# A change to a kernel

A Trainium2 kernel in Tile. Each change is traced through the code before it is run; then its result is given, and at the end why.

## The inputs

From the reference program:

~~~python
D_MODEL = 1024
BATCH = 1
SEQ = 128
DEPTH = 2
DEC_BATCH = 1
DEC_SEQ = 512
PAST_LEN = 128
GRID_W = 64
HEAD_DIM = 64
A_HEADS = 8
A_DK = HEAD_DIM
A_DV = HEAD_DIM
A_W = A_HEADS * A_DV
CONV_K = 5
CHUNK = 64
B_HEADS = 8
B_KV = 2
C_HEADS = 8
C_KV = 2
WINDOW = 128
QBLOCK = 128
D_FF = 4 * D_MODEL
ROPE_THETA = 10000.0
EPS = 1e-6
IN_SIZES = (3 * A_W, A_W, 2 * A_HEADS, 2 * A_HEADS,
            B_HEADS * HEAD_DIM, B_KV * HEAD_DIM, B_KV * HEAD_DIM,
            C_HEADS * HEAD_DIM, C_KV * HEAD_DIM, C_KV * HEAD_DIM, 3 * D_MODEL)
IN_COLS = sum(IN_SIZES)
kernel_name = "hybrid_flow_prefix_gdn_gqa_swa"
~~~

The reference program's inputs, by name, type and shape:

~~~text
x_prompt: float32 [1, 128, 1024]
x_sample: float32 [1, 512, 1024]
cache_k_glob: float32 [1, 2, 128, 2, 64]
cache_v_glob: float32 [1, 2, 128, 2, 64]
cache_k_win: float32 [1, 2, 128, 2, 64]
cache_v_win: float32 [1, 2, 128, 2, 64]
state_delta: float32 [1, 2, 2, 8, 64, 64]
c: float32 [1, 1024]
c_ctx: float32 [1024]
w_mod: float32 [2, 1024, 6144]
b_mod: float32 [2, 6144]
ln1: float32 [2, 1024]
ln2: float32 [2, 1024]
w_in: float32 [2, 1024, 6688]
conv_qkv: float32 [2, 5, 1536]
a_log: float32 [2, 2, 8]
dt_bias: float32 [2, 2, 8]
a_norm: float32 [2, 64]
qk_norm: float32 [2, 4, 64]
sink: float32 [2, 8]
w_br_a: float32 [2, 512, 1024]
w_br_b: float32 [2, 512, 1024]
w_br_c: float32 [2, 512, 1024]
w_o: float32 [2, 1024, 1024]
w_ff1: float32 [2, 1024, 4096]
w_ff2: float32 [2, 4096, 1024]
~~~

## The kernel

This version passes the check below. Parts that the changes do not touch are left out, as marked.

~~~python
from contextlib import ExitStack
import numpy as np
import concourse.bass as bass
import concourse.tile as tile
from concourse import mybir
from concourse._compat import with_exitstack
F32 = mybir.dt.float32
F32R = mybir.dt.float32r
BF16 = mybir.dt.bfloat16
U32 = mybir.dt.uint32
AF = mybir.ActivationFunctionType
ALU = mybir.AluOpType
AX = mybir.AxisListType
P = 128
DM = 1024
NT = 640
NL = 512
HALF = 320
DEPTH = 2
DFF = 4096
KC = 8
EPS = 1e-6
NEG = -1e30
C_ID, C_TRF, C_TRB, C_ONE, C_T64, C_I64, C_SEL, C_QM = 0, 128, 256, 384, 512, 640, 704, 706
C_N = 708
M_GDN, M_BND, M_N = 0, 192, 448
R_ALOG, R_DT, R_QKN, R_SNK = 0, 16, 32, 288
R_N = 296
SLOT = (0, 1, 3, 4, 5)
S_CACHE = 2
A_LN = [2.0 / (2 * i + 1) for i in range(9)]
def bc(ap, axis, n):
    a = ap.unsqueeze(axis)
    shape = list(a.shape)
    shape[axis] = n
    return a.broadcast_to(shape)
@with_exitstack
def kernel_body(ctx: ExitStack, tc: tile.TileContext, d: dict, dbg: dict | None = None):
    nc = tc.nc
    PE, ACT, DVE, POOL = nc.tensor, nc.scalar, nc.vector, nc.gpsimd
    def pool(name, side="left", bufs=1):
        return tc.tile_pool(name=name, bufs=bufs, side=side, reuse_waits="tile")
    cp = ctx.enter_context(tc.tile_pool(name="cp", bufs=1))
    wp = ctx.enter_context(tc.tile_pool(name="wp", bufs=3))
    psum = {}
    def psum_phase(name, **tags):
        if psum:
            psum["stk"].close()
        psum["stk"] = ExitStack()
        psum["pool"] = psum["stk"].enter_context(
            tc.tile_pool(name=name, bufs=1, space=bass.MemoryType.PSUM, reuse_waits="tile"))
        psum["tags"] = tags
    ctx.callback(lambda: psum["stk"].close())
    dp = ctx.enter_context(tc.tile_pool(name="dp", bufs=1, space=bass.MemoryType.DRAM))
    def dump(name, ap):
        if dbg is not None and name in dbg:
            nc.sync.dma_start(out=dbg[name], in_=ap)
    def bank(shape, tag="m", dt=F32):
        return psum["pool"].tile(shape, dt, name=tag, tag=tag, bufs=psum["tags"][tag])
# ... lines 60 to 63 left out
    MUL, ADD, SUB = ALU.mult, ALU.add, ALU.subtract
    cst = cp.tile([P, C_N], F32, name="cst")
# ... lines 66 to 73 left out
    identb = cp.tile([P, P], BF16, name="identb")
    DVE.tensor_copy(identb, ident)
    mraw = wp.tile([P, M_N], F32, name="wraw", tag="wraw", bufs=3)
    nc.sync.dma_start(out=mraw, in_=d["msk"])
    mskb = cp.tile([P, 3, 64], BF16, name="mskb")
    DVE.tensor_copy(mskb, mraw[:, M_GDN:M_GDN + 192].rearrange("p (d i) -> p d i", d=3))
    bandb = cp.tile([P, 2, P], BF16, name="bandb")
    DVE.tensor_copy(bandb, mraw[:, M_BND:M_BND + 256].rearrange("p (d i) -> p d i", d=2))
    ones1 = cp.tile([P, 1], F32, name="ones1")
    DVE.memset(ones1, 1.0)
    mhalf = cp.tile([P, 16], F32, name="mhalf")
    DVE.memset(mhalf, -0.5)
    def low():
        return tc.high_priority(offset=-4000)
    def split(hi, lo, src, lo_eng=None):
        ACT.copy(hi, src)
        (lo_eng or DVE).tensor_tensor(out=lo, in0=src, in1=hi.bitcast(F32), op=SUB)
    def load_w(src, pl, bufs, lo_eng=None):
        n, c = src.shape[1], src.shape[2]
        raw = wp.tile([P, n, c], F32, name="wraw", tag="wraw", bufs=3)
        wh = pl.tile([P, n, c], F32R, name="wh", tag="wh", bufs=bufs)
        wl = pl.tile([P, n, c], F32R, name="wl", tag="wl", bufs=bufs)
        nc.sync.dma_start(out=raw, in_=src)
        split(wh, wl, raw, lo_eng or POOL)
        return wh, wl
    def mm3(ps, wh, wl, xh, xl, first, last):
        PE.matmul(ps, lhsT=wh, rhs=xh, start=first, stop=False)
        PE.matmul(ps, lhsT=wh, rhs=xl, start=False, stop=False)
        PE.matmul(ps, lhsT=wl, rhs=xh, start=False, stop=last)
    def wcols(w, n, a=0, b=P):
        return [w[0][:, k, a:b] for k in range(n)], [w[1][:, k, a:b] for k in range(n)]
    def gemm_fm(w, xh, xl, half, tag="gm"):
        wh, wl = w
        ps = bank([P, HALF], tag)
        s = slice(half * HALF, half * HALF + HALF)
        n = len(wh)
        for k in range(n):
            mm3(ps, wh[k], wl[k], xh[:, k, s], xl[:, k, s], k == 0, k == n - 1)
        return ps
    def powm(out, in_):
        ptt(out=out, in0=in_, in1=mhalf[:, :in_.shape[1]], op=ALU.pow)
    def tanh_half(out, in_):
        ACT.activation(out, in_, AF.Tanh, scale=0.5)
    cc = cp.tile([P, KC, 2], F32, name="cc")
    nc.sync.dma_start(out=cc, in_=d["cc"])
    cth = cp.tile([P, KC, 2], F32, name="cth")
    tanh_half(cth, cc)
    csil = cp.tile([P, KC, 32], F32, name="csil")
# ... lines 122 to 125 left out
    for l in range(DEPTH):
        L = {}
        L["mod"] = cp.tile([P, 48, 2], F32, name=f"mod{l}")
        L["A"] = cp.tile([P, 2, KC, 2], F32, name=f"A{l}")
        L["g1h"] = cp.tile([P, KC, 2], F32, name=f"g1h{l}")
        lay.append(L)
    def mod_unit(l, u):
        L = lay[l]
        ps = bank([P, P], "m")
        for k2 in range(4):
            raw = wp.tile([P, 2, 512], F32, name="wraw", tag="wraw", bufs=3)
# ... lines 137 to 141 left out
        sb = wp.tile([P, P], F32, name="modsb", tag="modsb", bufs=2)
# ... lines 143 to 154 left out
    SEGS = {0: [(0, HALF, 0)], 1: [(HALF, NL, 0), (NL, NT, 1)]}
    GRPS = {0: [(0, 128), (128, 256), (256, 320)], 1: [(320, 384), (384, 512), (512, 640)]}
    def norm(l, n, half, x, hh, hl, npool):
        L = lay[l]
        t0, t1 = half * HALF, half * HALF + HALF
        sh = L["mod"][:, (0 if n == 0 else 24):(8 if n == 0 else 32)]
        acc = npool.tile([P, HALF], F32, name="nacc", tag="nacc", bufs=2)
        for k in range(KC):
            if k == 0:
                ACT.activation(acc, x[:, k, t0:t1], AF.Square)
            else:
                sq = npool.tile([P, HALF], F32, name="nsq", tag="nsq", bufs=2)
# ... lines 167 to 169 left out
        var = npool.tile([P, 3], F32, name="nvar", tag="nvar", bufs=2)
# ... lines 171 to 175 left out
        rstd = npool.tile([P, 3], F32, name="nrstd", tag="nrstd", bufs=2)
# ... lines 177 to 181 left out
        for k in range(KC):
            tmp = npool.tile([P, HALF], F32, name="ntmp", tag="ntmp", bufs=3)
# ... lines 184 to 189 left out
    x_spill = dp.tile([P, KC, NT], F32, name="x_spill")
    a_spill = dp.tile([4, P, NT], F32, name="a_spill")
    t_spill = dp.tile([6, 5, P, 256], F32, name="t_spill")
    g_spill = dp.tile([24, P, NT], F32, name="g_spill")
    hp_ = ctx.enter_context(tc.tile_pool(name="hp", bufs=1, side="right"))
    xpool = ExitStack()
    xp = xpool.enter_context(pool("xp0", "right"))
    x = xp.tile([P, KC, NT], F32, name="x")
# ... lines 198 to 200 left out
    def load_params(l, names):
        shapes = {"b_mod": [P, 48], "ln": [P, 2, KC], "rows": [P, R_N], "conv": [P, 12, 5], "an": [P, 1]}
        for n in names:
            lay[l][n] = cp.tile(shapes[n], F32, name=f"{n}{l}", tag=n, bufs=1 if n == "rows" else 2)
            nc.sync.dma_start(out=lay[l][n], in_=d[n][l])
    psum_phase("ps_in", gm=2, m=4)
    for l in range(DEPTH):
        L = lay[l]
# ... lines 209 to 213 left out
        hh = hp_.tile([P, KC, NT], F32R, name="hh", tag="hh")
        hl = hp_.tile([P, KC, NT], F32R, name="hl", tag="hl")
# ... lines 216 to 225 left out
        def gemm_tm(pieces, t, ps):
            sl = slice(t * P, t * P + P)
            for k in range(KC):
                w = pieces[k // 4]
                PE.matmul(ps, lhsT=hh[:, k, sl], rhs=w[0][:, k % 4], start=(k == 0), stop=False)
                PE.matmul(ps, lhsT=hl[:, k, sl], rhs=w[0][:, k % 4], start=False, stop=False)
                PE.matmul(ps, lhsT=hh[:, k, sl], rhs=w[1][:, k % 4], start=False, stop=(k == KC - 1))
        WB, NG = 3, 8
        GB = dict(cb=2, fraw=2, fgt=2, tm=6, gss=2, grs=2, sv=4, Y=2, wm=5, bb=5, qe=5, op=5)
        psum_phase(f"ps_gd{l}", gm=2, s2=1, m=4)
        gd = ExitStack()
        gp = gd.enter_context(pool(f"gd{l}", "left"))
        def gtile(shape, tag, dt=F32):
            return gp.tile(shape, dt, name=tag, tag=tag, bufs=GB.get(tag, 1))
        def gdn_feat(hp):
            sk = gtile([P, 3, 642], "sk")
            for i in range(3):
                cb = gtile([P, 646], "cb")
                for a, b in ((0, 2), (514, 516), (644, 646)):
                    POOL.memset(cb[:, a:b], 0.0)
                w = wcols(load_w(d["w_fm"][l, hp * 3 + i], gp, WB), KC)
                for half in range(2):
                    ps = gemm_fm(w, hh, hl, half)
                    if half == 0:
                        ACT.copy(cb[:, 2:322], ps)
                    else:
                        ACT.copy(cb[:, 322:514], ps[:, 0:192])
                        ACT.copy(cb[:, 516:644], ps[:, 192:320])
                acc = sk[:, i]
                ci = (4 + hp, hp, 8 + hp)[i]
                ACT.mul(acc, cb[:, 0:642], L["conv"][:, ci, 0:1])
                for j in range(1, 5):
                    stt(out=acc, in0=cb[:, j:j + 642], scalar=L["conv"][:, ci, j:j + 1], in1=acc, op0=MUL, op1=ADD)
                th = gtile([P, 642], "so")
                tanh_half(th, acc)
                stt(out=acc, in0=th, scalar=1.0, in1=acc, op0=ADD, op1=MUL)
            return sk
        def tm_unit(blk):
            pieces = [load_w(d["w_tm"][l, blk, i], gp, WB) for i in range(2)]
            for t in range(5):
                ps = bank([P, 256], "gm")
                with low():
                    gemm_tm(pieces, t, ps)
                raw = gtile([P, 256], "fraw")
                ACT.copy(raw, ps)
                nc.sync.dma_start(out=t_spill[blk, t], in_=raw)
        def gate_unit(j):
            w = wcols(load_w(d["w_fm"][l, 16 + j], gp, WB), KC)
            gt = gtile([P, NT], "fgt")
            for half in range(2):
                s = slice(half * HALF, half * HALF + HALF)
                with low():
                    ps = gemm_fm(w, hh, hl, half)
                tanh_half(gt[:, s], ps)
            nc.sync.dma_start(out=g_spill[j], in_=gt)
# ... lines 281 to 283 left out
        if l == 0:
            mods = [(0.5, mod_unit, (i // 12, i % 12)) for i in range(4, 24)]
            step = len(units) / len(mods)
            for i, u in enumerate(mods):
                units.insert(i + int((i + 1) * step), u)
        total = sum(u[0] for u in units)
        credit = [0.0]
        def fill(share):
            credit[0] += share * total
            while units and credit[0] >= units[0][0] - 1e-6:
                n, f, a = units.pop(0)
                credit[0] -= n
                f(*a)
        sk0 = gdn_feat(0)
        ba = gtile([P, 5, 32], "ba")
        wba = load_w(d["w_ba"][l], gp, WB)
        for t in range(5):
            ps = bank([P, 32], "gm")
            sl = slice(t * P, t * P + P)
            for k in range(KC):
                PE.matmul(ps, lhsT=hh[:, k, sl], rhs=wba[0][:, k], start=(k == 0), stop=False)
                PE.matmul(ps, lhsT=hl[:, k, sl], rhs=wba[0][:, k], start=False, stop=False)
                PE.matmul(ps, lhsT=hh[:, k, sl], rhs=wba[1][:, k], start=False, stop=(k == KC - 1))
            ACT.copy(ba[:, t], ps)
        X = gtile([P, 2, 2, 5, 8], "ee")
        bar = ba.rearrange("p t (a d h) -> p a d t h", a=2, d=2)
        ts(out=X[:, 0], in0=bar[:, 0], scalar1=-1.0, scalar2=None, op0=MUL)
        dtr = row[:, R_DT:R_DT + 16].rearrange("p (d h) -> p d h", d=2)
        tt(out=X[:, 1], in0=bar[:, 1], in1=bc(dtr, 2, 5), op=ADD)
        Xf = X.rearrange("p a d t h -> p (a d t h)")
        sa, su, sz, s2 = (gtile([P, 160], n) for n in ("kgb", "qeg", "kq", "gi"))
        sp = gtile([P, 2, 2, 5, 8], "rm")
        spf = sp.rearrange("p a d t h -> p (a d t h)")
        ACT.activation(sa, Xf, AF.Abs)
        ACT.activation(su, sa, AF.Exp, scale=-1.0)
        ts(out=sa, in0=su, scalar1=2.0, scalar2=None, op0=ADD)
        DVE.reciprocal(out=sa, in_=sa)
        tt(out=sz, in0=su, in1=sa, op=MUL)
        tt(out=s2, in0=sz, in1=sz, op=MUL)
        ts(out=sa, in0=s2, scalar1=A_LN[8], scalar2=None, op0=MUL)
        for i in range(7, 0, -1):
            stt(out=sa, in0=sa, scalar=A_LN[i], in1=s2, op0=ADD, op1=MUL)
# ... lines 326 to 329 left out
        lnb = gtile([P, 2, 5, 8], "lnb")
        ts(out=lnb, in0=sp[:, 0], scalar1=-1.0, scalar2=None, op0=MUL)
        g = gtile([P, 2, 5, 8], "g")
        for dd in range(2):
# ... lines 334 to 337 left out
        for dd in range(2):
            gr = g[:, dd].rearrange("p t h -> p (t h)")
            PE.matmul(pgc[:, 0, dd], lhsT=tri[dd], rhs=gr, start=True, stop=True)
            PE.matmul(pgc[:, 1, dd], lhsT=onesc, rhs=gr, start=True, stop=True)
            for c in range(2):
                PE.matmul(gs[64 * dd:64 * dd + 64, c], lhsT=onesc[:, 64 * c:64 * c + 64], rhs=gr,
                          start=True, stop=True)
        gc = gtile([P, 2, 5, 8], "gc")
        DVE.tensor_copy(gc.rearrange("p d t h -> p d (t h)"), pgc[:, 0])
        c3 = gtile([P, 3, 5, 8], "c3")
        tt(out=c3[:, 0:2], in0=gc, in1=lnb, op=SUB)
        ts(out=c3[:, 2], in0=gc[:, 1], scalar1=-1.0, scalar2=None, op0=MUL)
        kbe = gtile([P, 2, 5, 8], "kbe")
        tt(out=kbe.rearrange("p d t h -> p d (t h)"), in0=pgc[:, 1],
# ... lines 352 to 358 left out
        for i in range(2):
            stt(out=neg[:, i], in0=nd, scalar=qmask[:, i:i + 1], in1=eg[:, 1], op0=MUL, op1=ADD)
        ts(out=neg, in0=neg, scalar1=-1.0, scalar2=None, op0=MUL)
        egs = gtile([P, 2, 5, 8], "egs")
        ACT.activation(egs.rearrange("p c t h -> p c (t h)"), gs, AF.Exp)
        stA = gtile([P, 8, 64], "stA")
        nc.sync.dma_start(out=stA, in_=d["state"][l])
        cnt = [0, 0]
        def gdn_prep(hp, t, sk, stg):
            off = t * P if t < 4 else 514
            h2 = slice(2 * hp, 2 * hp + 2)
            ptm = bank([P, 3, P], "m")
            for i in range(3):
                PE.transpose(ptm[:, i], sk[:, i, off:off + P], ident)
            tm = gtile([P, 3, 2, 64], "tm")
            sq = gtile([P, 4, 64], "gsq")
            kq4 = ptm[:, 0:2].rearrange("p a (h e) -> p (a h) e", h=2)
            ACT.activation(sq, kq4, AF.Square)
            ss = gtile([P, 4], "gss")
            DVE.tensor_reduce(out=ss, in_=sq, axis=AX.X, op=ADD)
            POOL.tensor_scalar(out=ss[:, 0:2], in0=ss[:, 0:2], scalar1=4 * EPS, scalar2=1.0, op0=ADD, op1=MUL)
            POOL.tensor_scalar(out=ss[:, 2:4], in0=ss[:, 2:4], scalar1=4 * EPS, scalar2=64.0, op0=ADD, op1=MUL)
            rs = gtile([P, 4], "grs")
            powm(rs, ss)
            tt(out=tm[:, 1:3].rearrange("p a h e -> p (a h) e"), in0=kq4, in1=bc(rs, 2, 64), op=MUL)
            ACT.mul(tm[:, 0].rearrange("p h e -> p (h e)"), ptm[:, 2], 0.5)
            pkq = bank([P, 2, P], "m")
            for i in range(2):
                PE.transpose(pkq[:, i], tm[:, 1 + i].rearrange("p h e -> p (h e)"), ident)
            kq = gtile([P, 2, P], "kq")
            ACT.copy(kq, pkq)
            rm = gtile([P, 3, 2, 64], "rm")
            lb = gtile([P, 2, 64], "rlb")
            ptt(out=rm[:, 0:2], in0=bc(g[:, :, t, h2], 3, 64), in1=bc(t64, 2, 2), op=MUL)
            ptt(out=lb, in0=bc(lnb[:, 1, t, h2], 2, 64), in1=bc(i64, 1, 2), op=MUL)
            ptt(out=rm[:, 2], in0=lb, in1=rm[:, 1], op=SUB)
            pgr = bank([P, 3, 2, 64], "m")
            PE.matmul(pgr, lhsT=onesc, rhs=rm, start=True, stop=False)
            PE.matmul(pgr, lhsT=identb, rhs=bc(mskb, 2, 2), start=False, stop=True)
            ee = gtile([P, 3, 2, 64], "ee")
            tt(out=ee, in0=pgr, in1=bc(c3[:, :, t, h2], 3, 64), op=SUB)
            ACT.activation(ee, ee, AF.Exp)
            pk = bank([P, 2, 512], "s2")
            for h in range(2):
                for c in range(2):
                    PE.matmul(pk[64 * c:64 * c + 64, h, 0:128], lhsT=kq[64 * h:64 * h + 64, 0, 64 * c:64 * c + 64],
                              rhs=kq[64 * h:64 * h + 64, :, 64 * c:64 * c + 64], start=True, stop=True)
            LB, AB = lbd[cnt[0] % NLB], abd[cnt[0] % NLB]
            cnt[0] += 1
            for q in range(4):
                s = slice(32 * q, 32 * q + 32)
                a, b = 32 * (q % 2), 32 * (1 - q % 2)
                so = slice(32 * (q ^ 1), 32 * (q ^ 1) + 32)
                tt(out=stg[s, 4 * t:4 * t + 4].rearrange("p (k h) i -> p k h i", k=2),
                   in0=bc(pk[s, :, a:a + 32], 1, 2), in1=ee[s, 0:3:2, :, a:a + 32], op=MUL)
                tt(out=LB[s, :, so], in0=pk[s, :, b:b + 32], in1=ee[s, q % 2, :, b:b + 32], op=MUL)
            for c in range(2):
                s = slice(64 * c, 64 * c + 64)
                tt(out=AB[s, :, s].rearrange("p (d h) i -> p d h i", d=2), in0=bc(pk[s, :, 64:128], 1, 2),
                   in1=ee[s, 0:2], op=MUL)
            return dict(tm=tm, LB=LB, AB=AB)
        def gdn_solve(stg):
            W = gtile([P, 32, 32], "sv")
            XX = gtile([P, 32, 32], "sv")
            tmp = gtile([P, 256], "stmp")
            DVE.transpose(out=W.rearrange("p i j -> p (i j)"), in_=stg.rearrange("p u i -> p i u"))
            POOL.memset(XX, 0.0)
            POOL.memset(XX.rearrange("p a b -> p (a b)")[:, 0:1024:33], 1.0)
            for s in range(31):
                n, m = 31 - s, s + 1
                tv = tmp[:, 0:n * m].rearrange("p (a b) -> p a b", a=n)
                tt(out=tv, in0=bc(W[:, s + 1:32, s], 2, m), in1=bc(XX[:, s, 0:m], 1, n), op=MUL)
                tt(out=XX[:, s + 1:32, 0:m], in0=XX[:, s + 1:32, 0:m], in1=tv, op=SUB)
            da = gtile([P, 32, 32], "sv")
            db = gtile([P, 32, 32], "sv")
            DVE.transpose(out=da.rearrange("p u r -> p r u"), in_=XX.rearrange("p r c -> p (r c)"))
            DVE.transpose(out=db.rearrange("p u c -> p c u"), in_=XX.rearrange("p r c -> p c r"))
            return da, db
        def gdn_post(hp, t, pr, da, db):
            i = cnt[1] % NBD
            cnt[1] += 1
            D1, D2 = dbd[2 * i], dbd[2 * i + 1]
            tm, LB, AB = pr["tm"], pr["LB"], pr["AB"]
            h2 = slice(2 * hp, 2 * hp + 2)
            for q in range(4):
                s = slice(32 * q, 32 * q + 32)
                fa, fb = da[s, 4 * t:4 * t + 2], db[s, 4 * t + 2:4 * t + 4]
                POOL.tensor_copy(D1[s, :, s], fb if q % 2 else fa)
                ACT.copy(D2[s, :, s], fa if q % 2 else fb)
            kgb = gtile([P, 2, 2, 64], "kgb")
            qeg = gtile([P, 2, 2, 64], "qeg")
            ptt(out=kgb, in0=bc(tm[:, 1], 1, 2), in1=bc(kbe[:, :, t, h2], 3, 64), op=MUL)
            ptt(out=qeg.rearrange("p h d e -> p d h e"), in0=bc(tm[:, 2], 1, 2), in1=bc(eg[:, :, t, h2], 3, 64), op=MUL)
            tt(out=tm[:, 2], in0=tm[:, 1], in1=bc(neg[:, 0, t, h2], 2, 64), op=MUL)
            tt(out=tm[:, 1], in0=tm[:, 1], in1=bc(neg[:, 1, t, h2], 2, 64), op=MUL)
            Y = gtile([P, 4, P], "Y")
            pz = bank([P, 2, P], "m")
            for h in range(2):
                PE.matmul(pz[:, h], lhsT=D1[:, h], rhs=tm[:, 0:3:2, h], start=True, stop=True)
            ACT.copy(Y.rearrange("p (d h) e -> p d (h e)", d=2), bc(pz.rearrange("p h e -> p (h e)"), 1, 2))
            pv = bank([P, 2, 2, 64], "m")
            for h in range(2):
                PE.matmul(pv[:, h], lhsT=LB[:, h], rhs=Y[:, h], start=True, stop=True)
            r2 = gtile([P, 2, 2, 64], "r2")
            tt(out=r2, in0=tm[:, 0:2].rearrange("p s h e -> p h s e"), in1=pv, op=SUB)
            py = bank([P, 2, P], "m")
            for h in range(2):
                PE.matmul(py[:, h], lhsT=D2[:, h], rhs=r2[:, h].rearrange("p s e -> p (s e)"), start=True, stop=True)
            for dd in range(2):
                DVE.copy_predicated(Y[:, 2 * dd:2 * dd + 2].rearrange("p h e -> p (h e)"),
                                    qmask[:, 1 - dd:2 - dd].bitcast(U32).broadcast_to([P, 256]),
                                    py.rearrange("p h e -> p (h e)"))
            def yv(u):
                return Y[:, u, 0:64]
            def yw(u):
                return Y[:, u, 64:128]
            wm = gtile([P, 2, 2, 64], "wm")
            bb = gtile([P, 2, 2, 64], "bb")
            gi = gtile([P, 2, 2, 64], "gi")
            ptt(out=gi, in0=bc(egs[:, :, t, h2], 3, 64), in1=bc(bc(i64, 1, 2), 1, 2), op=MUL)
            for c in range(2):
                s = slice(64 * c, 64 * c + 64)
                pwb = bank([P, 2, 2, 64], "m")
                for h in range(2):
                    for dd in range(2):
                        u = dd * 2 + h
                        o = slice(64 * dd, 64 * dd + 64)
                        PE.matmul(pwb[o, 0, h], lhsT=yw(u)[s], rhs=kgb[s, dd, h], start=True, stop=True)
                    for dd in range(2):
                        u = dd * 2 + h
                        o = slice(64 * dd, 64 * dd + 64)
                        PE.matmul(pwb[o, 1, h], lhsT=kgb[s, dd, h], rhs=yv(u)[s], start=True, stop=True)
                tt(out=wm[:, c], in0=pwb[:, 0], in1=gi[:, c], op=ADD)
                ACT.copy(bb[:, c], pwb[:, 1])
            pq = bank([P, 2, P], "m")
            for h in range(2):
                PE.matmul(pq[:, h], lhsT=qeg[:, h].rearrange("p d e -> p (d e)"), rhs=ident, is_transpose=True,
                          start=True, stop=False, skip_group_check=True)
                for dd in range(2):
                    u = dd * 2 + h
                    PE.matmul(pq[64 * dd:64 * dd + 64, h], lhsT=yw(u), rhs=AB[:, u], start=False, stop=True,
                              skip_group_check=True)
            qe = gtile([P, 2, P], "qe")
            ACT.copy(qe, pq)
            po = bank([P, P], "m")
            for dd in range(2):
                for h in range(2):
                    u = dd * 2 + h
                    PE.matmul(po[64 * h:64 * h + 64], lhsT=yv(u), rhs=AB[:, u], start=(dd == 0), stop=(dd == 1))
            op_ = gtile([P, P], "op")
            ACT.copy(op_, po)
            return dict(wm=wm, bb=bb, qe=qe, op=op_)
        def gdn_scan(hp, post, oh):
            H = gtile([P, 10, 2, 64], "H")
            Hf = gtile([P, 2, 64], "Hf")
            h2 = slice(2 * hp, 2 * hp + 2)
            POOL.tensor_copy(H[0:64, 0], stA[0:64, h2])
            POOL.tensor_copy(H[64:128, 7], stA[64:128, h2])
            POOL.memset(H[0:64, 8], 0.0)
            POOL.memset(H[64:128, 9], 0.0)
            def step(cf, cb_, of, ob):
                ps = bank([P, 2, 64], "m")
                for h in range(2):
                    for dd, c in ((0, cf), (1, cb_)):
                        s = slice(64 * dd, 64 * dd + 64)
                        PE.matmul(ps[s, h], lhsT=post[c // 2]["wm"][s, c % 2, h], rhs=H[s, c, h],
                                  start=True, stop=True)
                for dd, c, o in ((0, cf, of), (1, cb_, ob)):
                    s = slice(64 * dd, 64 * dd + 64)
                    tt(out=o[s], in0=ps[s], in1=post[c // 2]["bb"][s, c % 2], op=ADD)
            for n in range(7):
                step(n, 7 - n, H[:, n + 1], H[:, 6 - n])
            step(8, 9, H[:, 9], H[:, 8])
            step(9, 8, Hf, Hf)
            nc.sync.dma_start(out=d["o_state"][l, :, h2], in_=Hf)
            for t in range(5):
                ps = bank([P, P], "m")
                for c in range(2):
                    for h in range(2):
                        PE.matmul(ps[64 * h:64 * h + 64, 64 * c:64 * c + 64], lhsT=H[:, 2 * t + c, h],
                                  rhs=post[t]["qe"][:, h, 64 * c:64 * c + 64], start=True, stop=True)
                tt(out=oh[:, t * P:t * P + P], in0=ps, in1=post[t]["op"], op=ADD)
        def gdn_out(hp, oh):
            w = wcols(load_w(d["w_fm"][l, 12 + hp], gp, WB), KC)
            zz = gtile([P, NT], "zz")
            for half in range(2):
                s = slice(half * HALF, half * HALF + HALF)
                ps = gemm_fm(w, hh, hl, half)
                zt = gtile([P, HALF], "zh")
                tanh_half(zt, ps)
                stt(out=zz[:, s], in0=zt, scalar=1.0, in1=ps, op0=ADD, op1=MUL)
            so = gtile([P, NT], "so")
            ACT.activation(so, oh, AF.Square)
            pst = bank([P, 5, 2], "m")
            for t in range(5):
                for c in range(2):
                    PE.matmul(pst[64 * c:64 * c + 64, t], lhsT=so[:, t * P + 64 * c:t * P + 64 * c + 64], rhs=sel2,
                              start=True, stop=True)
            vr = gtile([P, 10], "vr")
            ts(out=vr, in0=pst.rearrange("p t h -> p (t h)"), scalar1=4.0 / 64, scalar2=4 * EPS, op0=MUL, op1=ADD)
            rv = gtile([P, 5, 2], "rv")
            powm(rv.rearrange("p t h -> p (t h)"), vr)
            stt(out=zz, in0=oh, scalar=L["an"][:, 0:1], in1=zz, op0=MUL, op1=MUL)
            pb = bank([P, 4, P], "m")
            pb2 = bank([P, P], "m")
            for t in range(5):
                for h in range(2):
                    o = slice(64 * h, 64 * h + 64)
                    PE.matmul(pb[o, t] if t < 4 else pb2[o], lhsT=rv[:, t, h:h + 1].broadcast_to([P, 64]), rhs=ident,
                              start=True, stop=True)
            tt(out=zz[:, 0:NL], in0=zz[:, 0:NL], in1=pb.rearrange("p t i -> p (t i)"), op=MUL)
            tt(out=zz[:, NL:NT], in0=zz[:, NL:NT], in1=pb2, op=MUL)
            nc.sync.dma_start(out=a_spill[hp], in_=zz)
        NBD, NLB = 2, 5
        lbd = [gtile([P, 2, P], f"lbd{i}") for i in range(NLB)]
        dbd = [gtile([P, 2, P], f"dbd{i}") for i in range(2 * NBD)]
        abd = [gtile([P, 4, P], f"abd{i}") for i in range(NLB)]
        for z in lbd + dbd + abd:
            POOL.memset(z, 0.0)
        def new_stg():
            stg = gtile([P, 32, 32], "sv")
            POOL.memset(stg[:, 20:32], 0.0)
            return stg
        stg = new_stg()
        prep = []
        for t in range(5):
            prep.append(gdn_prep(0, t, sk0, stg))
            fill(0.03)
        dab = gdn_solve(stg)
        for hp in range(4):
            if hp < 3:
                sk, stg = gdn_feat(hp + 1), new_stg()
            nprep, post = [], []
            for t in range(5):
                post.append(gdn_post(hp, t, prep[t], *dab))
                fill(0.03)
                if hp < 3:
                    nprep.append(gdn_prep(hp + 1, t, sk, stg))
            if hp < 3:
                ndab = gdn_solve(stg)
            oh = gtile([P, NT], "oh")
            gdn_scan(hp, post, oh)
            fill(0.03)
            gdn_out(hp, oh)
            fill(0.03)
            prep, dab = nprep, ndab
        fill(1.0)
        gd.close()
        ystk = ExitStack()
        yp = ystk.enter_context(pool(f"yp{l}", "right"))
        ya = yp.tile([P, 4, NT], F32, name="ya", tag="ya")
# ... lines 610 to 615 left out
        def atile(shape, tag, bufs=1, dt=F32):
            return ap.tile(shape, dt, name=tag, tag=tag, bufs=bufs)
# ... lines 618 to 637 left out
        def k_store(kf, slot, KT):
            st = atile([P, 2, 2, 2, 64], "kst", 1, F32R)
            ACT.copy(st[:, :, 0], bc(kf, 2, 2))
            tt(out=st[:, :, 1], in0=bc(kf, 2, 2), in1=st[:, :, 0].bitcast(F32), op=SUB)
            pt = bank([P, 4, P], "m")
            sv = st.bitcast(F32).rearrange("p k a r e -> p (k a) (r e)")
            for i in range(4):
                PE.transpose(pt[:, i], sv[:, i], ident)
            ACT.copy(KT[:, :, :, slot * P:slot * P + P], pt.rearrange("p (k a) j -> p k a j", k=2))
        def v_store(vf, slot, VT):
            ACT.copy(VT[:, slot, :, 64:128], vf)
            tt(out=VT[:, slot, :, 0:64], in0=vf, in1=VT[:, slot, :, 64:128].bitcast(F32), op=SUB)
# ... lines 650 to 652 left out
        def attention(m, yt):
            qn = row[:, R_QKN:R_QKN + 256].rearrange("p (n e) -> p n e", n=4)
            tabs = []
            for i in range(2):
                TA = atile([P, 4, 64], f"TA{i}")
                TB = atile([P, 4, 64], f"TB{i}")
# ... lines 659 to 667 left out
            KT = atile([P, 2, 2, 768], "KT", 1, F32R)
            VT = atile([P, 6, 2, P], "VT", 1, F32R)
# ... lines 670 to 686 left out
            for kv in range(2):
                QT = atile([P, 5, 4, P], "QT", 1, F32R)
# ... lines 689 to 768 left out
        yh = bp.tile([P, 4, NT], F32R, name="yh", tag="yh")
        yl = bp.tile([P, 4, NT], F32R, name="yl", tag="yl")
        mg = bp.tile([P, KC, NT], F32, name="mg", tag="mg")
        def ysplit(yt):
            for c in range(4):
                split(yh[:, c], yl[:, c], yt[:, c])
        def branch(bi, first):
            for j2 in range(4):
                wb = load_w(d["w_br"][l, bi, j2], ap, 2)
                for jj in range(2):
                    j = j2 * 2 + jj
                    jg = bi * 8 + j
                    if jg < NG:
                        gts = bp.tile([P, NT], F32, name="gts", tag="gts", bufs=3)
# ... lines 783 to 786 left out
                    for half in range(2):
# ... lines 788 to 790 left out
                        else:
                            pg = gemm_fm(wg, hh, hl, half)
                            gt = bp.tile([P, HALF], F32, name="gt", tag="gt", bufs=2)
# ... lines 794 to 800 left out
        yb = bp.tile([P, 4, NT], F32, name="yb", tag="yb")
        ysplit(ya)
        attention(0, yb)
        yc = yp.tile([P, 4, NT], F32, name="yc", tag="ya")
# ... lines 805 to 813 left out
        mh = hp_.tile([P, KC, NT], F32R, name="mh", tag="hh")
        ml = hp_.tile([P, KC, NT], F32R, name="ml", tag="hl")
# ... lines 816 to 823 left out
        x = xp.tile([P, KC, NT], F32, name="x")
        for j in range(KC):
            nc.sync.dma_start(out=x[:, j], in_=d["xT"][:, j] if l == 0 else x_spill[:, j])
        def resid(j, half, ps, gate):
            t0 = half * HALF
            for a, b, c in SEGS[half]:
                stt(out=x[:, j, a:b], in0=ps[:, a - t0:b - t0], scalar=gate[:, j, c:c + 1], in1=x[:, j, a:b],
                    op0=MUL, op1=ADD)
# ... lines 832 to 838 left out
        h2h = hp_.tile([P, KC, NT], F32R, name="h2h", tag="hh")
        h2l = hp_.tile([P, KC, NT], F32R, name="h2l", tag="hl")
# ... lines 841 to 844 left out
        with pool(f"ff{l}", "left") as fp:
            def ff1(gi_):
                rh = fp.tile([P, 4, NT], F32R, name="rh", tag="rh", bufs=2)
                rl = fp.tile([P, 4, NT], F32R, name="rl", tag="rl", bufs=2)
                for c in range(4):
                    w = wcols(load_w(d["w_ff1"][l, gi_ * 4 + c], fp, 5, DVE), KC)
                    for half in range(2):
                        s = slice(half * HALF, half * HALF + HALF)
                        ps = gemm_fm(w, h2h, h2l, half)
                        r = fp.tile([P, HALF], F32, name="fr", tag="fr", bufs=2)
                        ACT.activation(r, ps, AF.Relu)
                        r2 = fp.tile([P, HALF], F32, name="fr2", tag="fr2", bufs=2)
# ... lines 857 to 917 left out
def _pack(w):
# ... lines 919 to 928 left out
    rows = np.concatenate([w["a_log"].reshape(DEPTH, 16), w["dt_bias"].reshape(DEPTH, 16),
                           w["qk_norm"].reshape(DEPTH, 256), w["sink"]], 1)
# ... lines 931 to 937 left out
    def fm(cols):
        return cols.reshape(DEPTH, KC, P, -1, P).transpose(0, 3, 2, 1, 4)
    q, k, v = fm(wi[:, :, 0:512]), fm(wi[:, :, 512:1024]), fm(wi[:, :, 1024:1536])
    qkv = np.stack([k, q, v], 2).reshape(DEPTH, 12, P, KC, P)
    o["w_fm"] = a(np.concatenate([qkv, fm(wi[:, :, 1536:2048]), fm(wi[:, :, 3616:6688])], 1))
    def tm(cols):
        n = cols.shape[-1]
        return cols.reshape(DEPTH, 2, 4, P, n).transpose(0, 1, 3, 2, 4)
# ... lines 946 to 949 left out
    def kc(x, g, kk, c):
        return x.reshape(DEPTH, g, kk, P, -1, c).transpose(0, 1, 4, 3, 2, 5)
# ... lines 952 to 956 left out
_OUTS = {"yT": (P, KC, NT), "o_kg": (DEPTH, P, 2, 64), "o_vg": (DEPTH, P, 2, 64), "o_kw": (DEPTH, P, 2, 64),
         "o_vw": (DEPTH, P, 2, 64), "o_state": (DEPTH, P, 8, 64)}
def kernel(**inputs):
# ... lines 960 to 965 left out
    d = {n: nc.dram_tensor(n, a.shape, _mybir.dt.from_np(a.dtype), kind="ExternalInput").ap()
         for n, a in arrays.items()}
    for n, s in _OUTS.items():
        d[n] = nc.dram_tensor(n, s, F32, kind="ExternalOutput").ap()
# ... lines 970 to 977 left out
~~~

## The check

Each version is built for the chip and then run in the instruction-level simulator with its race detector on. The run must end, and the outputs must be finite and agree with the reference within bounds. A version can fail by a data race, a semaphore race, a deadlock, NaN or inf, wrong values, a read of memory that it has not written, or a refusal by the build. The simulator fills memory that was never written with NaN and refuses most reads of bytes that still belong to an earlier tile. Tile gives a tile its slot at its first write; tiles of one tag take their slots in the order in which the code first writes them, while other ready work may be reordered; a deadlock over slots is found when the kernel is built.

## Change 1, to the kernel above

~~~diff
--- before.py
+++ after.py
@@ -34,6 +34,31 @@
     shape = list(a.shape)
     shape[axis] = n
     return a.broadcast_to(shape)
+def seq(*gens):
+    for g in gens:
+        yield from g
+def pipe(gens, depth):
+    gens, active = list(gens), []
+    while gens or active:
+        while gens and len(active) < depth:
+            active.append(gens.pop(0))
+        for g in list(active):
+            try:
+                next(g)
+            except StopIteration:
+                active.remove(g)
+        yield
+def weave(*gens):
+    active = list(gens)
+    while active:
+        live = False
+        for g in list(active):
+            try:
+                live |= next(g) is None
+            except StopIteration:
+                active.remove(g)
+        if not live:
+            return
 @with_exitstack
 def kernel_body(ctx: ExitStack, tc: tile.TileContext, d: dict, dbg: dict | None = None):
     nc = tc.nc
@@ -231,14 +256,14 @@
                 PE.matmul(ps, lhsT=hl[:, k, sl], rhs=w[0][:, k % 4], start=False, stop=False)
                 PE.matmul(ps, lhsT=hh[:, k, sl], rhs=w[1][:, k % 4], start=False, stop=(k == KC - 1))
         WB, NG = 3, 8
-        GB = dict(cb=2, fraw=2, fgt=2, tm=6, gss=2, grs=2, sv=4, Y=2, wm=5, bb=5, qe=5, op=5)
+        PD, QD, NBD, NLB = 2, 2, 2, 5
+        GB = dict(cb=1, fraw=2, fgt=1, tm=NLB, gss=2, grs=2, sv=4, Y=2, kgb=2, qeg=2, r2=2, gi=2, gsq=2, kq=2, rm=2, rlb=2, ee=2, wm=5, bb=5, qe=5, op=5)
         psum_phase(f"ps_gd{l}", gm=2, s2=1, m=4)
         gd = ExitStack()
         gp = gd.enter_context(pool(f"gd{l}", "left"))
         def gtile(shape, tag, dt=F32):
             return gp.tile(shape, dt, name=tag, tag=tag, bufs=GB.get(tag, 1))
-        def gdn_feat(hp):
-            sk = gtile([P, 3, 642], "sk")
+        def gdn_feat(hp, sk):
             for i in range(3):
                 cb = gtile([P, 646], "cb")
                 for a, b in ((0, 2), (514, 516), (644, 646)):
@@ -251,15 +276,17 @@
                     else:
                         ACT.copy(cb[:, 322:514], ps[:, 0:192])
                         ACT.copy(cb[:, 516:644], ps[:, 192:320])
+                yield
                 acc = sk[:, i]
                 ci = (4 + hp, hp, 8 + hp)[i]
                 ACT.mul(acc, cb[:, 0:642], L["conv"][:, ci, 0:1])
                 for j in range(1, 5):
                     stt(out=acc, in0=cb[:, j:j + 642], scalar=L["conv"][:, ci, j:j + 1], in1=acc, op0=MUL, op1=ADD)
+                yield
                 th = gtile([P, 642], "so")
                 tanh_half(th, acc)
                 stt(out=acc, in0=th, scalar=1.0, in1=acc, op0=ADD, op1=MUL)
-            return sk
+                yield
         def tm_unit(blk):
             pieces = [load_w(d["w_tm"][l, blk, i], gp, WB) for i in range(2)]
             for t in range(5):
@@ -288,13 +315,18 @@
                 units.insert(i + int((i + 1) * step), u)
         total = sum(u[0] for u in units)
         credit = [0.0]
+        def filler(share):
+            while True:
+                fill(share)
+                yield True
         def fill(share):
             credit[0] += share * total
             while units and credit[0] >= units[0][0] - 1e-6:
                 n, f, a = units.pop(0)
                 credit[0] -= n
                 f(*a)
-        sk0 = gdn_feat(0)
+        sk = gtile([P, 3, 642], "sk")
+        weave(gdn_feat(0, sk))
         ba = gtile([P, 5, 32], "ba")
         wba = load_w(d["w_ba"][l], gp, WB)
         for t in range(5):
@@ -363,8 +395,13 @@
         ACT.activation(egs.rearrange("p c t h -> p c (t h)"), gs, AF.Exp)
         stA = gtile([P, 8, 64], "stA")
         nc.sync.dma_start(out=stA, in_=d["state"][l])
-        cnt = [0, 0]
-        def gdn_prep(hp, t, sk, stg):
+        cnt, busy, dbusy = [0, 0], {}, {}
+        def gdn_prep(hp, t, sk, stg, out):
+            ix = cnt[0] % NLB
+            cnt[0] += 1
+            while busy.get(ix):
+                yield
+            busy[ix] = True
             off = t * P if t < 4 else 514
             h2 = slice(2 * hp, 2 * hp + 2)
             ptm = bank([P, 3, P], "m")
@@ -378,13 +415,16 @@
             DVE.tensor_reduce(out=ss, in_=sq, axis=AX.X, op=ADD)
             POOL.tensor_scalar(out=ss[:, 0:2], in0=ss[:, 0:2], scalar1=4 * EPS, scalar2=1.0, op0=ADD, op1=MUL)
             POOL.tensor_scalar(out=ss[:, 2:4], in0=ss[:, 2:4], scalar1=4 * EPS, scalar2=64.0, op0=ADD, op1=MUL)
+            yield
             rs = gtile([P, 4], "grs")
             powm(rs, ss)
             tt(out=tm[:, 1:3].rearrange("p a h e -> p (a h) e"), in0=kq4, in1=bc(rs, 2, 64), op=MUL)
             ACT.mul(tm[:, 0].rearrange("p h e -> p (h e)"), ptm[:, 2], 0.5)
+            yield
             pkq = bank([P, 2, P], "m")
             for i in range(2):
                 PE.transpose(pkq[:, i], tm[:, 1 + i].rearrange("p h e -> p (h e)"), ident)
+            yield
             kq = gtile([P, 2, P], "kq")
             ACT.copy(kq, pkq)
             rm = gtile([P, 3, 2, 64], "rm")
@@ -392,19 +432,22 @@
             ptt(out=rm[:, 0:2], in0=bc(g[:, :, t, h2], 3, 64), in1=bc(t64, 2, 2), op=MUL)
             ptt(out=lb, in0=bc(lnb[:, 1, t, h2], 2, 64), in1=bc(i64, 1, 2), op=MUL)
             ptt(out=rm[:, 2], in0=lb, in1=rm[:, 1], op=SUB)
+            yield
             pgr = bank([P, 3, 2, 64], "m")
             PE.matmul(pgr, lhsT=onesc, rhs=rm, start=True, stop=False)
             PE.matmul(pgr, lhsT=identb, rhs=bc(mskb, 2, 2), start=False, stop=True)
+            yield
             ee = gtile([P, 3, 2, 64], "ee")
             tt(out=ee, in0=pgr, in1=bc(c3[:, :, t, h2], 3, 64), op=SUB)
             ACT.activation(ee, ee, AF.Exp)
+            yield
             pk = bank([P, 2, 512], "s2")
             for h in range(2):
                 for c in range(2):
                     PE.matmul(pk[64 * c:64 * c + 64, h, 0:128], lhsT=kq[64 * h:64 * h + 64, 0, 64 * c:64 * c + 64],
                               rhs=kq[64 * h:64 * h + 64, :, 64 * c:64 * c + 64], start=True, stop=True)
-            LB, AB = lbd[cnt[0] % NLB], abd[cnt[0] % NLB]
-            cnt[0] += 1
+            yield
+            LB, AB = lbd[ix], abd[ix]
             for q in range(4):
                 s = slice(32 * q, 32 * q + 32)
                 a, b = 32 * (q % 2), 32 * (1 - q % 2)
@@ -412,12 +455,13 @@
                 tt(out=stg[s, 4 * t:4 * t + 4].rearrange("p (k h) i -> p k h i", k=2),
                    in0=bc(pk[s, :, a:a + 32], 1, 2), in1=ee[s, 0:3:2, :, a:a + 32], op=MUL)
                 tt(out=LB[s, :, so], in0=pk[s, :, b:b + 32], in1=ee[s, q % 2, :, b:b + 32], op=MUL)
+            yield
             for c in range(2):
                 s = slice(64 * c, 64 * c + 64)
                 tt(out=AB[s, :, s].rearrange("p (d h) i -> p d h i", d=2), in0=bc(pk[s, :, 64:128], 1, 2),
                    in1=ee[s, 0:2], op=MUL)
-            return dict(tm=tm, LB=LB, AB=AB)
-        def gdn_solve(stg):
+            out[t] = dict(tm=tm, LB=LB, AB=AB, ix=ix)
+        def gdn_solve(stg, out):
             W = gtile([P, 32, 32], "sv")
             XX = gtile([P, 32, 32], "sv")
             tmp = gtile([P, 256], "stmp")
@@ -429,14 +473,20 @@
                 tv = tmp[:, 0:n * m].rearrange("p (a b) -> p a b", a=n)
                 tt(out=tv, in0=bc(W[:, s + 1:32, s], 2, m), in1=bc(XX[:, s, 0:m], 1, n), op=MUL)
                 tt(out=XX[:, s + 1:32, 0:m], in0=XX[:, s + 1:32, 0:m], in1=tv, op=SUB)
+                if s % 3 == 2:
+                    yield
             da = gtile([P, 32, 32], "sv")
             db = gtile([P, 32, 32], "sv")
             DVE.transpose(out=da.rearrange("p u r -> p r u"), in_=XX.rearrange("p r c -> p (r c)"))
             DVE.transpose(out=db.rearrange("p u c -> p c u"), in_=XX.rearrange("p r c -> p c r"))
-            return da, db
-        def gdn_post(hp, t, pr, da, db):
+            out[:] = [da, db]
+            yield
+        def gdn_post(hp, t, pr, da, db, res):
             i = cnt[1] % NBD
             cnt[1] += 1
+            while dbusy.get(i):
+                yield
+            dbusy[i] = True
             D1, D2 = dbd[2 * i], dbd[2 * i + 1]
             tm, LB, AB = pr["tm"], pr["LB"], pr["AB"]
             h2 = slice(2 * hp, 2 * hp + 2)
@@ -451,19 +501,25 @@
             ptt(out=qeg.rearrange("p h d e -> p d h e"), in0=bc(tm[:, 2], 1, 2), in1=bc(eg[:, :, t, h2], 3, 64), op=MUL)
             tt(out=tm[:, 2], in0=tm[:, 1], in1=bc(neg[:, 0, t, h2], 2, 64), op=MUL)
             tt(out=tm[:, 1], in0=tm[:, 1], in1=bc(neg[:, 1, t, h2], 2, 64), op=MUL)
+            yield
             Y = gtile([P, 4, P], "Y")
             pz = bank([P, 2, P], "m")
             for h in range(2):
                 PE.matmul(pz[:, h], lhsT=D1[:, h], rhs=tm[:, 0:3:2, h], start=True, stop=True)
+            yield
             ACT.copy(Y.rearrange("p (d h) e -> p d (h e)", d=2), bc(pz.rearrange("p h e -> p (h e)"), 1, 2))
+            yield
             pv = bank([P, 2, 2, 64], "m")
             for h in range(2):
                 PE.matmul(pv[:, h], lhsT=LB[:, h], rhs=Y[:, h], start=True, stop=True)
+            yield
             r2 = gtile([P, 2, 2, 64], "r2")
             tt(out=r2, in0=tm[:, 0:2].rearrange("p s h e -> p h s e"), in1=pv, op=SUB)
+            yield
             py = bank([P, 2, P], "m")
             for h in range(2):
                 PE.matmul(py[:, h], lhsT=D2[:, h], rhs=r2[:, h].rearrange("p s e -> p (s e)"), start=True, stop=True)
+            yield
             for dd in range(2):
                 DVE.copy_predicated(Y[:, 2 * dd:2 * dd + 2].rearrange("p h e -> p (h e)"),
                                     qmask[:, 1 - dd:2 - dd].bitcast(U32).broadcast_to([P, 256]),
@@ -472,6 +528,7 @@
                 return Y[:, u, 0:64]
             def yw(u):
                 return Y[:, u, 64:128]
+            yield
             wm = gtile([P, 2, 2, 64], "wm")
             bb = gtile([P, 2, 2, 64], "bb")
             gi = gtile([P, 2, 2, 64], "gi")
@@ -490,6 +547,8 @@
                         PE.matmul(pwb[o, 1, h], lhsT=kgb[s, dd, h], rhs=yv(u)[s], start=True, stop=True)
                 tt(out=wm[:, c], in0=pwb[:, 0], in1=gi[:, c], op=ADD)
                 ACT.copy(bb[:, c], pwb[:, 1])
+                yield
+            yield
             pq = bank([P, 2, P], "m")
             for h in range(2):
                 PE.matmul(pq[:, h], lhsT=qeg[:, h].rearrange("p d e -> p (d e)"), rhs=ident, is_transpose=True,
@@ -498,16 +557,20 @@
                     u = dd * 2 + h
                     PE.matmul(pq[64 * dd:64 * dd + 64, h], lhsT=yw(u), rhs=AB[:, u], start=False, stop=True,
                               skip_group_check=True)
+            yield
             qe = gtile([P, 2, P], "qe")
             ACT.copy(qe, pq)
+            yield
             po = bank([P, P], "m")
             for dd in range(2):
                 for h in range(2):
                     u = dd * 2 + h
                     PE.matmul(po[64 * h:64 * h + 64], lhsT=yv(u), rhs=AB[:, u], start=(dd == 0), stop=(dd == 1))
+            yield
             op_ = gtile([P, P], "op")
             ACT.copy(op_, po)
-            return dict(wm=wm, bb=bb, qe=qe, op=op_)
+            busy[pr["ix"]] = dbusy[i] = False
+            res[t] = dict(wm=wm, bb=bb, qe=qe, op=op_)
         def gdn_scan(hp, post, oh):
             H = gtile([P, 10, 2, 64], "H")
             Hf = gtile([P, 2, 64], "Hf")
@@ -528,8 +591,10 @@
                     tt(out=o[s], in0=ps[s], in1=post[c // 2]["bb"][s, c % 2], op=ADD)
             for n in range(7):
                 step(n, 7 - n, H[:, n + 1], H[:, 6 - n])
+                yield
             step(8, 9, H[:, 9], H[:, 8])
             step(9, 8, Hf, Hf)
+            yield
             nc.sync.dma_start(out=d["o_state"][l, :, h2], in_=Hf)
             for t in range(5):
                 ps = bank([P, P], "m")
@@ -538,15 +603,19 @@
                         PE.matmul(ps[64 * h:64 * h + 64, 64 * c:64 * c + 64], lhsT=H[:, 2 * t + c, h],
                                   rhs=post[t]["qe"][:, h, 64 * c:64 * c + 64], start=True, stop=True)
                 tt(out=oh[:, t * P:t * P + P], in0=ps, in1=post[t]["op"], op=ADD)
+                if t % 2:
+                    yield
         def gdn_out(hp, oh):
             w = wcols(load_w(d["w_fm"][l, 12 + hp], gp, WB), KC)
             zz = gtile([P, NT], "zz")
             for half in range(2):
                 s = slice(half * HALF, half * HALF + HALF)
                 ps = gemm_fm(w, hh, hl, half)
+                yield
                 zt = gtile([P, HALF], "zh")
                 tanh_half(zt, ps)
                 stt(out=zz[:, s], in0=zt, scalar=1.0, in1=ps, op0=ADD, op1=MUL)
+            yield
             so = gtile([P, NT], "so")
             ACT.activation(so, oh, AF.Square)
             pst = bank([P, 5, 2], "m")
@@ -554,11 +623,14 @@
                 for c in range(2):
                     PE.matmul(pst[64 * c:64 * c + 64, t], lhsT=so[:, t * P + 64 * c:t * P + 64 * c + 64], rhs=sel2,
                               start=True, stop=True)
+            yield
             vr = gtile([P, 10], "vr")
             ts(out=vr, in0=pst.rearrange("p t h -> p (t h)"), scalar1=4.0 / 64, scalar2=4 * EPS, op0=MUL, op1=ADD)
+            yield
             rv = gtile([P, 5, 2], "rv")
             powm(rv.rearrange("p t h -> p (t h)"), vr)
             stt(out=zz, in0=oh, scalar=L["an"][:, 0:1], in1=zz, op0=MUL, op1=MUL)
+            yield
             pb = bank([P, 4, P], "m")
             pb2 = bank([P, P], "m")
             for t in range(5):
@@ -566,10 +638,10 @@
                     o = slice(64 * h, 64 * h + 64)
                     PE.matmul(pb[o, t] if t < 4 else pb2[o], lhsT=rv[:, t, h:h + 1].broadcast_to([P, 64]), rhs=ident,
                               start=True, stop=True)
+            yield
             tt(out=zz[:, 0:NL], in0=zz[:, 0:NL], in1=pb.rearrange("p t i -> p (t i)"), op=MUL)
             tt(out=zz[:, NL:NT], in0=zz[:, NL:NT], in1=pb2, op=MUL)
             nc.sync.dma_start(out=a_spill[hp], in_=zz)
-        NBD, NLB = 2, 5
         lbd = [gtile([P, 2, P], f"lbd{i}") for i in range(NLB)]
         dbd = [gtile([P, 2, P], f"dbd{i}") for i in range(2 * NBD)]
         abd = [gtile([P, 4, P], f"abd{i}") for i in range(NLB)]
@@ -579,28 +651,20 @@
             stg = gtile([P, 32, 32], "sv")
             POOL.memset(stg[:, 20:32], 0.0)
             return stg
-        stg = new_stg()
-        prep = []
-        for t in range(5):
-            prep.append(gdn_prep(0, t, sk0, stg))
-            fill(0.03)
-        dab = gdn_solve(stg)
+        stg, prep, dab = new_stg(), {}, []
+        weave(seq(pipe([gdn_prep(0, t, sk, stg, prep) for t in range(5)], PD), gdn_solve(stg, dab)), filler(0.008))
         for hp in range(4):
+            post, nprep, ndab = {}, {}, []
+            oh = gtile([P, NT], "oh")
+            a_chain = seq(pipe([gdn_post(hp, t, prep[t], *dab, post) for t in range(5)], QD), gdn_scan(hp, post, oh),
+                          gdn_out(hp, oh))
+            b_chain = seq()
             if hp < 3:
-                sk, stg = gdn_feat(hp + 1), new_stg()
-            nprep, post = [], []
-            for t in range(5):
-                post.append(gdn_post(hp, t, prep[t], *dab))
-                fill(0.03)
-                if hp < 3:
-                    nprep.append(gdn_prep(hp + 1, t, sk, stg))
-            if hp < 3:
-                ndab = gdn_solve(stg)
-            oh = gtile([P, NT], "oh")
-            gdn_scan(hp, post, oh)
-            fill(0.03)
-            gdn_out(hp, oh)
-            fill(0.03)
+                sk, stg = gtile([P, 3, 642], "sk"), new_stg()
+                b_chain = seq(gdn_feat(hp + 1, sk),
+                              pipe([gdn_prep(hp + 1, t, sk, stg, nprep) for t in range(5)], PD),
+                              gdn_solve(stg, ndab))
+            weave(a_chain, b_chain, filler(0.005))
             prep, dab = nprep, ndab
         fill(1.0)
         gd.close()
~~~

### Trace

1. The diff, hunk by hunk.
   - `seq` and `pipe` are Python generators and `weave` runs them; they only change emission order.
   - `GB`: `cb` 2→1, `fgt` 2→1, `tm` 6→5; `kgb qeg r2 gi gsq kq rm rlb ee` 1→2. `NBD`, `NLB` move up.
   - `gdn_feat`: `sk` becomes an argument; yields added.
   - `filler`, and `sk` filled by `weave(gdn_feat(0, sk))`.
   - `gdn_prep`: `ix`, `busy`, yields, result in `out[t]`; touches `tm`, `lbd`, `abd`, tags `m` and `s2`.
   - `gdn_solve`: yields, `out[:]`; tag `sv`.
   - `gdn_post`: `dbusy`, yields, `res[t]`; touches `dbd`, `Y`, `m`.
   - `gdn_scan`, `gdn_out`: yields; `H`, `gm`, `m`, `wh`/`wl`.
   - Driver: two chains plus filler for each `hp`.

2. Does `weave` end, and only when the work is done? `live |= next(g) is None` is true for a chain, because a bare `yield` gives None; `filler` yields True. A pass in which a chain advances continues; a pass with only the filler returns. If `a_chain` ends while `b_chain` yields, `live` stays True. `seq()` without arguments stops at once, which suits hp=3. Closed.

3. Are generator arguments bound too early? `*dab` and `prep[t]` are evaluated when `a_chain` is built. By then the previous `weave` has run `gdn_solve` to `out[:] = [da, db]` and every prep to `out[t] = ...`. `gdn_scan` reads `post[c // 2]` only when started, after `pipe` has finished all five posts. Each name has its writer first.

4. `ix` and `busy`. For hp=0 the preps take 0..4 and set `busy`. In the hp=0 pass, `gdn_prep(1, 0, ...)` takes 5 % 5 = 0 and spins until post 0 sets `busy[pr["ix"]] = ... False`. Prep 1 does the same with 1, and the last prep with 4. The cleared flag follows post's last use of `LB` and `AB` (the `po` matmuls), so a new prep's write is emitted after the old reads and Tile orders it. The posts never wait on preps, so the spin ends.

5. `dbusy` has two sets. Posts 0 and 1 take 0 and 1; they run in lockstep and finish in one round; posts 2 and 3 follow, then 4. At hp=1 the parity is swapped: 1,0,1,0,1. Two active posts never share a set. The zeroed off-diagonal blocks of `dbd` are not overwritten, since only `D1[s, :, s]` and `D2[s, :, s]` are written.

6. `sv`, 4 slots. In code order of first writes: stg0, W0, XX0, da0, db0 (stg0 is dead after the transpose into W), stg1, W1, XX1, da1, db1. XX1 needs a slot released, that of stg1, da0 or db0. Can the solve be emitted before the last post reads da0? Prep 4 needs `busy[4]` cleared by post 4, and the solve follows all preps, so every read of da0 and db0 is earlier in the code. No cycle.

7. `tm`, 5 slots: tile n+5 is first written by a prep that waited for the post of tile n, so its readers are earlier. `Y`, `kgb`, `qeg`, `r2`, `gi` have 2 slots and two active posts. `kq`, `rm`, `ee`, `gsq`, `rlb`, `gss`, `grs` have 2 with two active preps. `wm`, `bb`, `qe`, `op` have 5, and a new `hp` starts after the old scan. The prologue's loans (`sa`, `su`, `X`, `sp`) fit the larger tiles.

8. `s2`, one slot. Prep A writes pk, yields; prep B's pk matmuls come in code before A's reads of pk. B waits for A's release. Do A's reads need anything after B's pk? They need pk A and `ee` A, both produced already, and write `stg`, `LB`, `AB`. DVE can go on while PE waits. No cycle.

9. `m`, four slots. Two posts and two preps may hold four across a yield, and `mod_unit` may ask for a fifth. A cycle needs a holder whose last read depends on a later `m` tile. The last reads in the chains and the filler: ptm→`tm`; pkq→`kq`; pgr→`ee`; pz→`Y`; pv→`r2`; py→`Y`; pwb→`wm`/`bb`; pq→`qe`; po→`op`; the `ps` tiles of `gdn_scan`→`H`, `Hf` and `oh`; pst→`vr`; pb and pb2→`zz`; in `mod_unit`, `ps`→`modsb` and `pt`→`mod`. None needs another later `m` tile; the SBUF slots depend on earlier code (steps 6, 7). Closed.

10. `wh`/`wl`, 3 slots, with `gdn_out` holding one across a yield: could a filler unit take three between the two halves? That would block, since the second half's `gm` tile comes after the unit's. Only one pass lies between the halves. By then `gdn_feat` of the next head pair is done (nine yields against dozens for the posts). One `fill(0.005)` adds a small credit, and leftover credit stays below the next unit's weight, so about one unit runs: `tm_unit` loads two, a gate one, a mod none. Tiles n, n+1, n+2 fit. The weights of `tm_unit` and `gate_unit` are in left-out lines; a weight spread large enough to pop two loading units at once is not shown. In `gm` itself, the held `ps` is read into `zh` and `zz`, which need no later `gm`.

11. `cb=1`: one feat is active, and each conv finishes before the next `cb` memset. `so`: `th` and the square tile are each written and read inside one segment. `fgt=1` only delays.

12. SBUF growth: +1024 for each of `kgb`, `qeg`, `r2`, `gi`, `gsq`, `kq` (6144), +1536 each for `rm`, `ee`, +512 `rlb` = 9728; less 2584 + 2560 + 1536 = 6680. Net +3048 bytes per partition. Printed tiles: `hh`/`hl` 40960, `wp` 13312, `cp` about 8624, and `gd` about 145912. In `gd`: sk 7704, cb 2584, wh/wl 24576, so 2568, fraw 2048, fgt 2560, tm 7680, sv 16384, stmp 1024, Y 4096, doubled tags 8192+2048+2048+3072+1024+3072, wm/bb 10240, qe/op 7680, small 3776, stA 2048, H/Hf/oh/zz/zh 12032, lbd/dbd/abd 19456. The sum is about 208808, against the about 208 KiB that the Trainium skill's SBUF page gives as usable on trn2. About 3,900 remain. Left-out constant tiles may take part of this; nothing printed shows them exceeding it. PSUM: gm 2 + s2 2 + m 4 = 8 banks, unchanged.

13. Do yields split an accumulation group? The Trainium skill's PSUM page says a `first_mm` clears bits over a bank and the quadrants written. The pgr, pq and po groups each lie in one segment, and another tile has another bank, so interleaving cannot clear them. `low()` contains no yield.

14. Weighing: no operand became new to its engine, and every moved read has its writer. The riskiest access is the early reuse of `lbd`/`abd`/`sv` by the next head pair, closed by `while busy.get(ix): yield`. Residual risks are space (step 12) and `wh` slots (step 10). The forecast is a pass.

Verdict before the run: it passes the check (chance of passing: 80 in 100).

### Result

The version passed the check.

## Why change 1 passed

A near version deadlocked:

~~~text
DeadlockException: Deadlock detected!
Tile rows1_17647 (needed by I-17648, InstDMACopy from kernel.py::230) is waiting for a slot of tag 'rows' of pool 'cp' (bufs=1); all of that tag's slots are held by rows0_111.
Tile H_5057 (needed by I-5059, InstTensorCopy from kernel.py::578) is waiting for a slot of tag 'H' (without tag= or offset=, a tile's tag is its name) of pool 'gd0' (bufs=1); all of that tag's slots are held by H_3209.
Tile gi_2206 (needed by I-2207, InstTensorTensor from kernel.py::535) is waiting for a slot of tag 'gi' (without tag= or offset=, a tile's tag is its name) of pool 'gd0' (bufs=1); all of that tag's slots are held by gi_2191.
[cut]
~~~

From that version to this one:

~~~diff
--- before.py
+++ after.py
@@ -257,6 +257,6 @@
                 PE.matmul(ps, lhsT=hh[:, k, sl], rhs=w[1][:, k % 4], start=False, stop=(k == KC - 1))
         WB, NG = 3, 8
-        PD, QD, NBD, NLB = 2, 2, 2, 6
-        GB = dict(cb=2, fraw=2, fgt=2, tm=NLB, gss=2, grs=2, sv=4, Y=2, wm=5, bb=5, qe=5, op=5)
+        PD, QD, NBD, NLB = 2, 2, 2, 5
+        GB = dict(cb=1, fraw=2, fgt=1, tm=NLB, gss=2, grs=2, sv=4, Y=2, kgb=2, qeg=2, r2=2, gi=2, gsq=2, kq=2, rm=2, rlb=2, ee=2, wm=5, bb=5, qe=5, op=5)
         psum_phase(f"ps_gd{l}", gm=2, s2=1, m=4)
         gd = ExitStack()
~~~

The easiest break is in the tags that a generator keeps across a `yield`. `pipe` with `QD` = 2 advances two posts in turn, so the second writes its `gi` while the first still needs its own. The first writes `gi`, reads `gi[:, c]` for c = 0, yields, and reads it for c = 1 only in its next step. `kgb` and `qeg` are also read after later yields; with `PD` = 2 the preps keep `kq`, `rm` and `ee` likewise.

The line that keeps it right is the new `GB`, which gives these tags 2 slots. A third post or prep enters only after an active one has ended, so an older tile's readers all come earlier in the code.

The near version left them out of `GB`, so `GB.get(tag, 1)` gave one slot. The message shows `gi_2206` waiting for `gi_2191`, which holds the only slot. The pair is likely the two active posts. The full cycle is not printed; likely the second post's blocked work and `m` tiles stood ahead of the first post's c = 1 work. The `rows` and `H` entries are likely downstream. Its other edits, `cb`, `fgt` and `NLB` smaller, give back space.

The rule, from the code and the message: a tag with fewer slots than generators that hold its tile across a yield is safe only where the older tile's last reads need nothing that waits behind the newer tile. `s2` shows the safe case: two preps hold `pk` across a yield with one slot, and step 8 finds no cycle.

On a chip. No chip run of this version is shown, and a pass in the simulator leaves that open.

The trace in hindsight. Step 7 decided it: "`gi` have 2 slots and two active posts", and the same for the prep tags. Step 14 ranked `lbd`/`abd`/`sv` reuse as riskiest, but the near version's printed message names `gi`. The recount of step 12 holds roughly: net growth about 3,050 bytes, `gd` about 146,000, total about 209,000, about 3,900 left. Steps 10 and 12 rested on left-out lines, the weights of `tm_unit` and `gate_unit` and some constant tiles; the pass settles for the build that space sufficed and that no `wh` deadlock arose.

To carry over. When straight-line code becomes interleaved generators, list each tag whose tile is still read after a yield and check that its slots cover the generators that hold it at one time, or that, as with `s2`, the older tile's last reads need nothing that waits behind the newer one.
